# A change to a kernel

A Trainium2 kernel in raw Bass. Each change is traced through the code before it is run; then its result is given, and at the end why.

## The inputs

From the reference program:

~~~python
D_MODEL = 1024
BATCH = 1
SEQ = 512
DEPTH = 2
CHUNK = 64
EPS = 1e-6
N_EVEN = (DEPTH + 1) // 2
N_ODD = DEPTH // 2
A_WIDTH = 512
A_BLOCKS = 8
A_BLOCK = A_WIDTH // A_BLOCKS
CONV_WIDTH = 4
RG_C = 8.0
B_HEADS = 8
B_HEAD_DIM = 64
B_WIDTH = B_HEADS * B_HEAD_DIM
LEFT_CHUNKS = 8
BAND = LEFT_CHUNKS + 1
REL_CLIP = 256
AB_IN = 2 * A_WIDTH + 3 * B_WIDTH
AB_MIX = A_WIDTH + B_WIDTH
C_HEADS = 8
C_DK = 128
C_DV = 128
C_WIDTH = C_HEADS * C_DK
C_IN = 2 * C_HEADS * C_DK + 2 * C_HEADS * C_DV
N_GROUPS = 4
EXPERTS_PER_GROUP = 8
N_EXPERTS = N_GROUPS * EXPERTS_PER_GROUP
TOP_K = 2
D_EXPERT = 512
MOE_BLOCK = 128
kernel_name = "hybrid_rglru_chunkattn_hgrn2_hmoe"
_drawn_inputs = setup_inputs
def setup_inputs(seed: int = 0) -> dict:
    key = jax.random.key(seed)
    ks = jax.random.split(key, 24)
    def nrm(k, shape, scale):
        return jax.random.normal(k, shape, jnp.float32) * scale
    u = jax.random.uniform(ks[11], (N_EVEN, A_WIDTH), jnp.float32, minval=0.9, maxval=0.999)
    log_a = jnp.log(u) / RG_C
    rg_lambda = log_a - jnp.log(-jnp.expm1(log_a))
    return {
        "x": nrm(ks[0], (BATCH, SEQ, D_MODEL), 1.0),
        "norm_mix_g": 1.0 + nrm(ks[1], (DEPTH, D_MODEL), 0.02),
        "norm_ffn_g": 1.0 + nrm(ks[2], (DEPTH, D_MODEL), 0.02),
        "norm_final_g": 1.0 + nrm(ks[3], (D_MODEL,), 0.02),
        "ab_w_in": nrm(ks[4], (N_EVEN, D_MODEL, AB_IN), D_MODEL ** -0.5),
        "ab_conv_w": nrm(ks[5], (N_EVEN, CONV_WIDTH, A_WIDTH), CONV_WIDTH ** -0.5),
        "ab_conv_b": nrm(ks[6], (N_EVEN, A_WIDTH), 0.01),
        "rg_w_a": nrm(ks[7], (N_EVEN, A_BLOCKS, A_BLOCK, A_BLOCK), A_BLOCK ** -0.5),
        "rg_b_a": nrm(ks[8], (N_EVEN, A_WIDTH), 0.01),
        "rg_w_x": nrm(ks[9], (N_EVEN, A_BLOCKS, A_BLOCK, A_BLOCK), A_BLOCK ** -0.5),
        "rg_b_x": nrm(ks[10], (N_EVEN, A_WIDTH), 0.01),
        "rg_lambda": rg_lambda,
        "attn_rel_bias": nrm(ks[12], (N_EVEN, B_HEADS, 2 * REL_CLIP + 1), 0.1),
        "ab_w_out": nrm(ks[13], (N_EVEN, AB_MIX, D_MODEL), AB_MIX ** -0.5),
        "c_w_in": nrm(ks[14], (N_ODD, D_MODEL, C_IN), D_MODEL ** -0.5),
        "c_lb_logits": nrm(ks[15], (N_ODD + 1, C_WIDTH), 0.5),
        "c_norm_g": 1.0 + nrm(ks[16], (N_ODD, C_HEADS * C_DV), 0.02),
        "c_w_out": nrm(ks[17], (N_ODD, C_HEADS * C_DV, D_MODEL), (C_HEADS * C_DV) ** -0.5),
        "moe_router_group": nrm(ks[18], (DEPTH, D_MODEL, N_GROUPS), D_MODEL ** -0.5),
        "moe_router_expert": nrm(ks[19], (DEPTH, D_MODEL, N_EXPERTS), D_MODEL ** -0.5),
        "moe_w_gate": nrm(ks[20], (DEPTH, N_EXPERTS, D_MODEL, D_EXPERT), D_MODEL ** -0.5),
        "moe_w_up": nrm(ks[21], (DEPTH, N_EXPERTS, D_MODEL, D_EXPERT), D_MODEL ** -0.5),
        "moe_w_down": nrm(ks[22], (DEPTH, N_EXPERTS, D_EXPERT, D_MODEL), D_EXPERT ** -0.5),
    }
def setup_inputs(seed=0):
    import zlib
    import numpy as np
    out = dict(_drawn_inputs(seed))
    spreads = {}
    factors = {'norm_final_g': 8.991, 'rg_b_a': 22.563, 'rg_b_x': 5.039, 'c_norm_g': 3.296}
    for name, (base, spread) in spreads.items():
        noise = np.random.default_rng([zlib.crc32(name.encode()), seed]).standard_normal(out[name].shape)
        drawn = base * np.exp(spread * noise) if base else spread * noise
        out[name] = __import__('jax').numpy.asarray(drawn.astype(out[name].dtype))
    for name, factor in factors.items():
        out[name] = (out[name] * factor).astype(out[name].dtype)
    return out
~~~

## The kernel

This version passes the check below. Parts that the changes do not touch are left out, as marked.

~~~python
from contextlib import ExitStack
import numpy as np
import concourse.bass as bass
from concourse import mybir
ALU = mybir.AluOpType
ACT = mybir.ActivationFunctionType
AX = mybir.AxisListType
F32 = mybir.dt.float32
U32 = mybir.dt.uint32
I32 = mybir.dt.int32
P = 128
D = 1024
T = 512
NT = T // P
NC = D // P
# ... lines 16 to 22 left out
NG, NPG = 4, 8
# ... lines 24 to 26 left out
CAP = 56
ROW = 64
# ... lines 29 to 33 left out
PICK = 2
PB = 2
CB = NC // PB
OFF = float(1 << 20)
SLOTS, SLOT = 9, 8 * 512
# ... lines 39 to 44 stand in the diff
    def __init__(self, count):
        self.uses = [0] * count
        self.jobs = {}
    def add(self, job, bank):
        self.jobs[job] = (bank, self.uses[bank])
        self.uses[bank] += 1
class Steps:
    def __init__(self, eng, sem):
        self.eng, self.sem, self.base, self.n = eng, sem, 0, 0
    def then(self, ins):
        self.n += 1
        ins.then_inc(self.sem, 1)
        self.eng.wait_ge(self.sem, self.base + self.n)
def trunk(nc, x, cols, final_g, ab_w_in, rg_w_a, rg_w_x, bias_rev, ab_w_out, c_w_in, c_w_out, router,
          w_gate, w_up, w_down, out):
    with ExitStack() as ctx:
        def sb(name, shape, dt=F32):
            return ctx.enter_context(nc.sbuf_tensor("sb_" + name, shape, dt))
        def sem(name):
            return ctx.enter_context(nc.semaphore(name))
# ... lines 65 to 83 left out
        ring = sb("ring", [P, SLOTS, SLOT])
# ... lines 85 to 93 left out
        gates = sb("gates", [P, 2, NT])
        late = sb("late", [P, 3, NT])
# ... lines 96 to 104 left out
        at, o = {}, 0
# ... lines 106 to 110 left out
        def carve(base, sizes):
            views, pos = {}, 0
            for name, shape in sizes:
                n = int(np.prod(shape))
                v = base[:, pos:pos + n]
                if len(shape) == 2:
                    v = v.rearrange("p (a b) -> p a b", a=shape[0])
                elif len(shape) == 3:
                    v = v.rearrange("p (a b c) -> p a b c", a=shape[0], b=shape[1])
                views[name] = v
                pos += n
            assert pos <= base.shape[1], (pos, base.shape)
            return views
        def slots(first, count):
            return ring[:, first:first + count, :].rearrange("p a b -> p (a b)")
        def chunked(row, c=NC):
            return row.rearrange("p (q c) -> p c q", c=c)
        def half_row(row, nb):
            return row.rearrange("p (c q) -> p c q", c=NC)[:, :, nb * 64:(nb + 1) * 64]
        low, high = work[:, 0:NC * T], work[:, NC * T:]
# ... lines 131 to 136 stand in the diff
                                      ("v", (4, T))]))
        m0.update(carve(slots(3, 3), [("s", (6, T)), ("pt", (4, T))]))
# ... lines 139 to 144 stand in the diff
                               ("st", (2, 3 * P)), ("sq", (T,)), ("rs", (T,))]))
        m1.update(carve(slots(8, 1), [("y", (8, T))]))
        hx = carve(low, [("hT", (NC, P)), ("junk", (D,)), ("sel", (NT, PICK * CAP)), ("M0", (NT, NE)), ("M1", (NT, NE)),
# ... lines 148 to 173 left out
        filled = [sem(f"filled{b}") for b in range(8)]
        drained = [sem(f"drained{b}") for b in range(8)]
        ring_in = [sem(f"ring_in{s}") for s in range(SLOTS)]
        x_in = [sem(f"x_in{t}") for t in range(NT)]
        vec_in, diag_in, router_in, final_in = (sem(n) for n in ("vec_in", "diag_in", "router_in", "final_in"))
        rtab_in, rtab_full, rtab_out, strip_ready = (sem(n) for n in ("rtab_in", "rtab_full", "rtab_out",
                                                                      "strip_ready"))
        strip_in = [sem(f"strip_in{j}") for j in range(4)]
        made, dve_made, diag_zero, eps_made = (sem(n) for n in ("made", "dve_made", "diag_zero", "eps_made"))
        dve_step, pool_step = sem("dve_step"), sem("pool_step")
        lam_in, lam_exp, cl_ready, lb_in, lb_exp = (sem(n) for n in ("lam_in", "lam_exp", "cl_ready", "lb_in",
                                                                     "lb_exp"))
        ss_ready, std_ready, rstd_ready, xh_ready, h_ready = (sem(n) for n in ("ss_ready", "std_ready", "rstd_ready",
                                                                               "xh_ready", "h_ready"))
        out_ready, out_stored = [sem(f"out_ready{t}") for t in range(NT)], sem("out_stored")
        h_made = sem("h_made")
        zero_made, zero_out, attn_zero = sem("zero_made"), sem("zero_out"), sem("attn_zero")
# ... lines 191 to 196 stand in the diff
        (f_ready, kk_ready, lf_ready, b_ready, sgg_ready, e_sub, e_exp, qk_ready, eb_ready, dl_sub, dl_exp, qe_ready,
         kh_ready, osq_ready, rs_ready, y_ready) = (
            sem(n) for n in ("f_ready", "kk_ready", "lf_ready", "b_ready", "sgg_ready", "e_sub", "e_exp", "qk_ready",
                             "eb_ready", "dl_sub", "dl_exp", "qe_ready", "kh_ready", "osq_ready", "rs_ready",
                             "y_ready"))
        (route_in, route_exp, one_hot, sel_ready, slots_hot, table_ready, flag_ready, router_scaled) = (
            sem(n) for n in ("route_in", "route_exp", "one_hot", "sel_ready", "slots_hot", "table_ready",
                             "flag_ready", "router_scaled"))
        ov_done = sem("more_done")
        moving = sem("moving")
        turning = sem("turning")
        silu_ready, half_out = sem("silu_ready"), sem("half_out")
        scattered = [sem(f"scattered{j}") for j in range(2)]
        yrow_in = [sem(f"yrow_in{t}") for t in range(NT)]
        rsum_ready, act_step = sem("rsum_ready"), sem("act_step")
        ov = [{k: sem(f"more{l}_{k}") for k in ("w", "pe", "dve", "act", "idx", "sel", "scatter", "tab", "tabpe",
                                                "step")} for l in range(2)]
        bk = Banks(8)
# ... lines 215 to 223 left out
        def plan_moe(l):
# ... lines 225 to 238 left out
            for e in range(NE):
                if e != 1:
                    bk.add(("gu", l, e), moe_bank(l, 3 if e >= NS and e % 2 else 7))
                bk.add(("ht", l, e), moe_bank(l, 4))
                bk.add(("dn", l, e), moe_bank(l, {NS + 1: 2, NS + 3: 7}.get(e, 5)))
            bk.add(("gt", l), moe_bank(l, 6))
            for t in range(NT):
# ... lines 246 to 260 stand in the diff
                    bk.add(("S", n, z), z)
                if 1 <= n <= NA:
                    bk.add(("T", n - 1, z), 2 + z)
            if n >= 2:
                bk.add(("O", n - 2), 4 + n % 2)
# ... lines 266 to 283 left out
        def wait_full(eng, job):
            b, n = bk.jobs[job]
            eng.wait_ge(filled[b], n + 1)
        def wait_drained(eng, job):
            b, n = bk.jobs[job]
            eng.wait_ge(drained[b], n + 1)
        def drains(ins, job):
            ins.then_inc(drained[bk.jobs[job][0]], 1)
        def bank(job):
            return ps[bk.jobs[job][0]]
        loads = [0] * SLOTS
        w0_in, w1_in, e_in = [], [], []
# ... lines 296 to 303 stand in the diff
                    place(w1_in, (0, 2, 1)[i % 3])
            for e in range(NE):
                e_in.append([])
                for part, s in enumerate(EXPERT_SLOTS[e % 3]):
                    if part < 2:
# ... lines 309 to 312 left out
        def wblock(s, n):
            return ring[:, s, :].rearrange("p (c n) -> p c n", c=n)
        block = ctx.enter_context(nc.Block())
        @block.sync
# ... lines 317 to 335 stand in the diff
            sp.wait_ge(rtab_out, 16)
            def strip(hd):
# ... lines 338 to 348 left out
            row = 2 * NC * (NG + NE)
            width, ffn_at = cols.shape[1], 2 * NC
            for a in range(NC):
                part = slice(16 * a, 16 * a + 16)
                for l in range(2):
                    sp.dma_start(rt[part, l, :, :], bass.AP(
                        tensor=router.tensor, offset=(l * NC + a) * (NG + NE),
                        ap=[[NC * row, 16], [row, NC], [1, NG + NE]])).then_inc(router_in, 16)
# ... lines 357 to 366 stand in the diff
                w, (s, _) = (w_gate, w_up, w_down)[part], e_in[l * NE + e][part]
                sp.dma_start(ring[:, s, :], by_partition(w[l, e:e + 1])).then_inc(ring_in[s], 16)
            def half_load(l, e, part, half):
                w, (s, _), n = (w_gate, w_up, w_down)[part], e_in[l * NE + e][part], SLOT // 2
                sp.dma_start(ring[:, s, half * n:(half + 1) * n],
                             by_partition(w[l, e:e + 1])[:, half * n:(half + 1) * n]
                             ).then_inc(half_in[e, part] if half == 0 and (e, part) in HALVES else ring_in[s], 16)
            def moe_loads(l):
                if l == 0:
# ... lines 376 to 379 left out
                    for part in range(2):
                        wait_full(sp, ("out", l, NT - 1, part))
# ... lines 382 to 489 left out
        def _(pe):
            def opens(job):
                b, n = bk.jobs[job]
                if n > 0:
                    pe.wait_ge(drained[b], n)
                return ps[b]
            def fills(ins, job):
                ins.then_inc(filled[bk.jobs[job][0]], 1)
            def turn_rows(n, tiles=range(NT)):
                for t in tiles:
                    pe.wait_ge(xh_ready, n // 2 * NT + t + 1)
                    src = xh if n == 0 else xh2
# ... lines 502 to 512 left out
            def out_part(l, block, y, t, nb, c):
                s, k = block
                job = ("out", l, t, nb)
                if c == 0:
                    pe.wait_ge(ring_in[s], 16 * k)
                    opens(job)
                mm = nc.tensor.matmul(bank(job)[:], y[:, c, t * P:(t + 1) * P], wblock(s, NC)[:, c, :],
                                      start=(c == 0), stop=(c == NC - 1))
                if c == NC - 1:
                    fills(mm, job)
            def out_proj(l, blocks, y, begun):
                n = 2 * l + 1
                for t in range(NT):
                    for c in range(begun[0][t], NC):
                        out_part(l, blocks[0], y, t, 0, c)
                for t in range(NT):
                    for c in range(begun[1][t], NC):
                        out_part(l, blocks[1], y, t, 1, c)
                        if t > 0 and c == 1:
                            turn_raw(l, t - 1)
                        if t > 0 and c == 3:
                            logits(l, t - 1)
                    if t > 0:
                        positions(l, t - 1)
                pick_first(l, 0, range(0, 4))
                turn_raw(l, NT - 1)
                pick_first(l, 0, range(4, 8))
                logits(l, NT - 1)
                pick_first(l, 1)
                positions(l, NT - 1)
                pick_first(l, 2)
# ... lines 544 to 586 left out
            def pick(l, g, b, steps):
                job, n = ("pick", l, g, b), PICK * CAP
                if steps[0] == 0:
                    pe.wait_ge(sel_ready, (l * (NE // PICK + 3)) + 3 + g + 1)
                    opens(job)
                for i in steps:
                    c, t = i // NT, i % NT
                    mm = halves(bank(job)[:, c * n:(c + 1) * n], h_cols(t, CB * b + c), me["sel"][:, t, 0:n],
# ... lines 595 to 620 stand in the diff
                    for z in range(2):
                        part = slice(64 * z, 64 * z + 64)
                        if a == 0:
                            opens(("S", n, z))
# ... lines 625 to 637 left out
            def values(n):
# ... lines 639 to 650 left out
                                              start=(kt == 0), stop=(kt == i))
                fills(mm, ("O", n))
# ... lines 653 to 669 stand in the diff
                     NA: [(c, 2) for c in range(4)], NA + 1: [(c, 2) for c in range(4, 7)]}
            for n in range(NA + 2):
# ... lines 672 to 675 left out
                for c, t in early.get(n, ()):
                    if c < 4:
# ... lines 678 to 693 stand in the diff
                    for z in range(2):
                        mm = nc.tensor.matmul(dst[64 * z:64 * z + CAP, :], me["xgT"][:, j, c, q * CAP:(q + 1) * CAP],
                                              wblock(slots[z], NC)[:, c, :], start=(c == 0), stop=(c == NC - 1))
# ... lines 697 to 715 left out
                    mm = nc.tensor.matmul(dst[0:CAP, 0:NE], me["A"][:, i // NT, i % NT, :],
                                          me["B"][:, i // NT, i % NT, :], start=(i == 0), stop=(i == 2 * NT - 1))
# ... lines 718 to 843 left out
                        mm = nc.tensor.matmul(bank(("add", l, t, nb))[:], diag[:, k if t == NT - 1 else 2, :],
                                              yrow(t)[:, k, nb * 512:(nb + 1) * 512], start=False, stop=(k == ks[-1]))
# ... lines 846 to 856 left out
                            mm = nc.tensor.matmul(ps[moe_bank(l, 6)][0:CAP, 0:NE], me["A"][:, i // NT, i % NT, :],
                                                  me["B"][:, i // NT, i % NT, :], start=(i == 0), stop=(i == 2 * NT - 1))
# ... lines 859 to 986 left out
        def _(act):
            A = nc.scalar.activation
# ... lines 989 to 1009 left out
            def take_turned(n, t):
                for half in range(2):
                    job = ("xt", n, t, half)
                    wait_full(act, job)
                    for c in range(4):
                        k = half * 4 + c
                        ins = A(xT[:, k, t * P:(t + 1) * P], bank(job)[:, c * P:(c + 1) * P], ACT.Copy,
                                scale=at["mix_g"][:, (n // 2) * NC + k:(n // 2) * NC + k + 1])
# ... lines 1018 to 1026 left out
            def final_rows(t):
# ... lines 1028 to 1030 left out
                A(chunked(xh2[:, t, :])[:, 0:n, :], hg[:, t, :].rearrange("p (c q) -> p c q", c=NC)[:, 0:n, :], ACT.Copy,
                  scale=rstd[:, 4, t:t + 1]).then_inc(out_ready[t], 1)
            def copy_raw(l, t):
                job = ("xt", 2 * l + 1, t, 1)
                wait_full(act, job)
                drains(A(hx["hT"][:, 4:8, :], bank(job)[:].rearrange("p (c t) -> p c t", c=4), ACT.Copy), job)
# ... lines 1037 to 1049 left out
            norm_x()
            act.wait_ge(lam_in, 1)
# ... lines 1052 to 1085 stand in the diff
                    for z in range(2):
                        wait_drained(act, ("S", n, z))
                        A(m0["s"][:, 2 * (n % 3) + z, 0:N], m0["s"][:, 2 * (n % 3) + z, 0:N], ACT.Exp, scale=-1.0,
                          bias=m0["nmx"][:, 2 * n + z:2 * n + z + 1], accum_out=m0["sum"][:, 2 * n + z:2 * n + z + 1]
                          ).then_inc(prob_exp, 1)
                if n >= 1:
                    q = n - 1
                    N = (q % NT + 1) * P
                    for z in range(2):
# ... lines 1095 to 1097 left out
                        drains(A(m0["pt"][:, 2 * (q % 2) + z, 0:N], bank(("T", q, z))[:, 0:N], ACT.Copy), ("T", q, z))
# ... lines 1099 to 1160 left out
            for H in range(HEADS_C + 2):
# ... lines 1162 to 1211 left out
                if new:
# ... lines 1213 to 1219 left out
                    drains(A(m1["sg"][:, H % 2, :], bank(("c", H, 3))[:], ACT.Silu), ("c", H, 3))
# ... lines 1221 to 1223 left out
        def _(pool):
# ... lines 1225 to 1231 left out
            g.memset(m0["wa"], 0.0).then_inc(diag_zero, 1)
            g.memset(m0["wx"], 0.0).then_inc(diag_zero, 1)
# ... lines 1234 to 1242 left out
                   ).then_inc(made, 1)
            g.iota(tokval[:], [[T, 2], [P, NT]], base=1, channel_multiplier=1,
# ... lines 1245 to 1250 stand in the diff
                v = masks[:, L - 1, :].rearrange("p (a b) -> p a b", a=nb)
                st.then(g.memset(masks[:, L - 1, :], 0.0))
# ... lines 1253 to 1256 left out
                ins = g.affine_select(out=w, in_=w, compare_op=ALU.is_gt, fill=0.0, base=m,
                                      pattern=[[2 * m, nb], [0, m]], channel_multiplier=-1)
                if L < LEVELS:
# ... lines 1260 to 1268 stand in the diff
                                            in_=me["rows"][0:CAP, j, :], in_offset=None,
                                            bounds_check=2 * T - 1, oob_is_err=False)
# ... lines 1271 to 1297 left out
            def mix_level(G, L):
                m = P >> L
                nb = T // (2 * m)
                view = lambda t: t.rearrange("p (a b) -> p a b", a=nb)
# ... lines 1302 to 1348 left out
        def _(dve):
# ... lines 1350 to 1354 left out
            def norm_rows(n, t):
                dve.wait_ge(rstd_ready, n * NT + t + 1)
                src, dst = xs[:, t, :], xh[:, t, :]
                if n == 2:
                    src, dst = h[:, t, :].rearrange("p (c q) -> p c q", c=NC), chunked(xh2[:, t, :])
# ... lines 1360 to 1415 left out
            def place_tile(l, t):
# ... lines 1417 to 1422 left out
                for e in range(PICK):
                    ins = select(l, t, e, hx["sel"][:, t, e * CAP:(e + 1) * CAP])
# ... lines 1425 to 1445 left out
            for t in range(NT):
                norm_col(0, t)
                norm_rows(0, t)
                if t == 1:
                    dve.wait_ge(vec_in, 16)
# ... lines 1451 to 1453 left out
            v.memset(m0["xa"][:, :, 0:3], 0.0).then_inc(dve_made, 1)
# ... lines 1455 to 1461 left out
            v.tensor_tensor(lbt[:, 0, :], at["lb0"], lb[:], ALU.subtract).then_inc(lb_in, 1)
            v.tensor_tensor(lbt[:, 1, :], at["lb1"], lb[:], ALU.subtract).then_inc(lb_in, 1)
# ... lines 1464 to 1473 left out
            st.then(v.tensor_scalar(w, lam, 0.0, 0.5, ALU.min, ALU.mult))
# ... lines 1475 to 1483 stand in the diff
                for j in (1, 2, 3):
                    ins = v.scalar_tensor_tensor(out=xc, in0=m0["xa"][:, m, j:j + T], scalar=taps[j], in1=xc,
                                                 op0=ALU.mult, op1=ALU.add)
                    if j < 3:
# ... lines 1488 to 1505 stand in the diff
            v.tensor_tensor(m0["i"], m0["i"], m0["xc"], ALU.mult).then_inc(rg_x, 1)
# ... lines 1507 to 1512 stand in the diff
            dve.wait_ge(gelu_t, 1)
# ... lines 1514 to 1522 stand in the diff
                                   op1=ALU.mult).then_inc(ya_ready, 1)
            for n in range(NA + 3):
                if n < NA:
                    pair, N = n // NT, (n % NT + 1) * P
                    for z in range(2):
# ... lines 1528 to 1535 left out
                        drains(v.tensor_tensor_reduce(m0["s"][:, 2 * (n % 3) + z, 0:N], bank(("S", n, z))[:, 0:N],
# ... lines 1537 to 1564 left out
            def selections(l, g):
                for t in range(NT):
                    for q in range(PICK):
                        ins = select(l, t, g * PICK + q, me["sel"][:, t, q * CAP:(q + 1) * CAP])
                ins.then_inc(sel_ready, 1)
            def slot_lists(l):
# ... lines 1571 to 1576 left out
                for k in range(2):
                    ins = v.tensor_tensor(me["A"][:, k, :, :], iota[:, 0:CAP].unsqueeze(1).broadcast_to([P, NT, CAP]),
# ... lines 1579 to 1594 left out
            def gate_values(l):
                dve.wait_ge(route_exp, l + 1)
                st.then(v.tensor_reduce(top[:, 0, :], ex[:, :, 0:NG], AX.X, ALU.add))
                st.then(v.tensor_scalar(top[:, 1, :], ex[:, :, NG], 1.0, None, ALU.add))
                st.then(v.tensor_tensor(top[:, 0, :], top[:, 0, :], top[:, 1, :], ALU.mult))
                st.then(v.reciprocal(gates[:, 0, :], top[:, 0, :]))
                st.then(v.tensor_tensor(gates[:, 1, :], gates[:, 0, :], ex[:, :, NG], ALU.mult))
# ... lines 1602 to 1680 left out
            def late_selections(l):
                for i in range(2):
                    for t in range(NT):
                        ins = v.tensor_scalar(late_sel[:, t, ROW * i:ROW * i + ROW], iota[:],
# ... lines 1685 to 1687 left out
            def more_blocks(l):
# ... lines 1689 to 1692 left out
                with dve.If(more > 0):
# ... lines 1694 to 1697 left out
                    with dve.Fori(0, per_e) as b:
# ... lines 1699 to 1701 left out
                        for k in range(2):
                            ins = v.tensor_tensor(me["A"][:, k, :, :], iota[:, 0:CAP].unsqueeze(1).broadcast_to([P, NT, CAP]),
# ... lines 1704 to 1930 left out
~~~

## The check

Each version is built for the chip and then run in the instruction-level simulator with its race detector on. The run must end, and the outputs must be finite and agree with the reference within bounds. A version can fail by a data race, a semaphore race, a deadlock, NaN or inf, wrong values, a read of memory that it has not written, or a refusal by the build. The simulator fills memory that was never written with NaN and refuses most reads of bytes that still belong to an earlier tile.

## Change 1, to the kernel above

~~~diff
--- before.py
+++ after.py
@@ -39,6 +39,11 @@
 EXPERT_SLOTS = ((3, 4, 5), (6, 7, 1), (2, 0, 8))
 HALVES = ((NE - 2, 0), (NE - 2, 1), (NE - 1, 0), (NE - 1, 1), (NE - 1, 2))
 GELU_A, GELU_B = 0.044715, 0.7978845608028654
+H2 = T // 2
+KH = NC // 2
+UNITS = 8
+UNIT_OF = {"xa": 0, "ga": 2, "q": 4, "k": 6}
+W_SLOT, V_SLOT = (0, 1, 2, 0, 1, 2, 0, 1), 2
 COLS = [("mix_g", 2 * NC), ("ffn_g", 2 * NC), ("conv_w", 4 * CONV), ("conv_b", 4), ("b_a", 4), ("b_x", 4),
         ("lam", 4), ("lb0", 8), ("lb1", 8), ("norm_g", 8)]
 class Banks:
@@ -131,6 +136,16 @@
         xT = low.rearrange("p (c t) -> p c t", c=NC)
         xh = ring[:, 8, :].rearrange("p (t d) -> p t d", t=NT)
         xs = ring[:, 5, :].rearrange("p (t d) -> p t d", t=NT)
+        def w_raw(u):
+            return ring[:, W_SLOT[u], 0:2048].rearrange("p (c n) -> p c n", c=NC)
+        def w_new(u, i):
+            return ring[:, W_SLOT[u], 2048 + 512 * i:2560 + 512 * i].rearrange("p (c n) -> p c n", c=KH)
+        def w_form(u, form):
+            raw = w_raw(u)
+            return {"11": raw[:, 0:KH, 0:P], "22": raw[:, KH:NC, P:2 * P], "5": raw[:, KH:NC, 0:P],
+                    "2": raw[:, 0:KH, P:2 * P], "1": w_new(u, 0), "6": w_new(u, 1), "7": w_new(u, 2)}[form]
+        def kept_sums(u):
+            return ring[:, W_SLOT[u], 3584:4096].rearrange("p (b t) -> p b t", b=2)
         m0 = carve(slots(6, 2), [("q", (4, T)), ("k", (4, T)), ("strip", (4, T)), ("wa", (4, P)),
                                  ("wx", (4, P)), ("nmx", (32,)), ("sum", (32,)), ("rs", (32,))])
         m0.update(carve(slots(3, 3), [("ga", (4, T)), ("xc", (4, T)), ("r", (4, T)), ("i", (4, T)), ("a", (4, T)),
@@ -139,6 +154,10 @@
         m0.update(carve(slots(8, 1), [("xa", (4, T + 4)), ("spare", (2, T))]))
         m0.update(carve(high, [("y", (8, T))]))
         m0.update(carve(high, [("rtab", (640,))]))
+        m0.update(carve(high[:, 2048:], [("x1", (KH, H2)), ("x6", (KH, H2)), ("u", (2, H2))]))
+        m0["x7"] = m0["spare"].rearrange("p a b -> p (a b)").rearrange("p (c t) -> p c t", c=KH)
+        x_form = {"1": m0["x1"], "6": m0["x6"], "7": m0["x7"], "11": xT[:, 0:KH, 0:H2], "22": xT[:, KH:NC, H2:T],
+                  "3": xT[:, 0:KH, H2:T], "4": xT[:, KH:NC, 0:H2]}
         m1 = carve(slots(6, 2), [("q", (2, T)), ("kk", (2, T)), ("b", (2, T)), ("v", (2, T)), ("sg", (2, T)),
                                  ("e", (2, T)), ("qk", (2, T)), ("attn", (2, T))])
         m1.update(carve(high, [("f", (T,)), ("eb", (T,)), ("qe", (2, T)), ("dl", (3, P)), ("kh", (3, P)),
@@ -191,6 +210,8 @@
         gu_half = sem("gu_half")
         half_in = {(e, part): sem(f"half_in{e}_{part}") for e, part in HALVES}
         late_ready, fin_ready, hg_ready = sem("late_ready"), sem("fin_ready"), [sem(f"hg_ready{t}") for t in range(NT)]
+        v_in = [sem(f"v_in{i}") for i in range(4)]
+        forms_ready, x_formed, u_made = sem("forms_ready"), sem("x_formed"), sem("u_made")
         xc_ready, rg_x, rg_a, rg_t, rg_m2, rg_m, gelu_in, gelu_t, ya_ready = (
             sem(n) for n in ("xc_ready", "rg_x", "rg_a", "rg_t", "rg_m2", "rg_m", "gelu_in", "gelu_t", "ya_ready"))
         prob_exp, prob_ready = sem("prob_exp"), sem("prob_ready")
@@ -246,15 +267,15 @@
                 for nb in range(2):
                     bk.add(("add", l, t, nb), moe_bank(l, ADD_BANKS[t][nb]))
         plan_norm(0)
-        for name, first in (("xa", 0), ("ga", 4), ("q", 0)):
-            for m in range(4):
-                bk.add((name, m), first + m)
         for m in range(4):
-            bk.add(("ra", m), 4 + m % 2)
-            bk.add(("ix", m), 6 + m % 2)
-        for name, first in (("k", 0), ("v", 4)):
-            for m in range(4):
-                bk.add((name, m), first + m)
+            bk.add(("v", m), 4 + m)
+        for u in range(UNITS):
+            for k, job in enumerate(("X", "Y", "Z")):
+                bk.add((job, u), 3 * (u % 2) + k)
+            bk.add(("Y2", u), 3 * (u % 2) + 1)
+        for m in range(4):
+            bk.add(("ra", m), 6)
+            bk.add(("ix", m), 7)
         for n in range(NA + 2):
             for z in range(2):
                 if n < NA:
@@ -296,8 +317,10 @@
         def place(lst, s):
             loads[s] += 1
             lst.append((s, loads[s]))
-        for i in range(7):
-            place(w0_in, i % 3)
+        for u in range(UNITS):
+            place(w0_in, W_SLOT[u])
+        for s in (2, 0):
+            place(w0_in, s)
         for l in range(2):
             if l == 1:
                 for i in range(HEADS_C + 2):
@@ -317,19 +340,24 @@
         def _(sp):
             for t in range(NT):
                 sp.dma_start(xs[:, t, :], x[0, t * P:(t + 1) * P, :]).then_inc(x_in[t], 16)
-            def w0_load(i):
-                s, _ = w0_in[i]
-                src = ab_w_in[0][:, i * 512:(i + 1) * 512] if i < 5 else \
-                    ab_w_out[0][:, (i - 5) * 512:(i - 4) * 512]
-                sp.dma_start(wblock(s, NC), src.rearrange("(c p) n -> p c n", p=P)).then_inc(ring_in[s], 16)
-            w0_load(0)
-            w0_load(1)
+            def unit_load(u):
+                sp.dma_start(w_raw(u), ab_w_in[0][:, u * 256:(u + 1) * 256].rearrange("(c p) n -> p c n", p=P)
+                             ).then_inc(ring_in[W_SLOT[u]], 16)
+            def out_load(nb):
+                s, _ = w0_in[UNITS + nb]
+                sp.dma_start(wblock(s, NC), ab_w_out[0][:, nb * 512:(nb + 1) * 512].rearrange("(c p) n -> p c n", p=P)
+                             ).then_inc(ring_in[s], 16)
+            for i in range(4):
+                sp.dma_start(wblock(V_SLOT, NC)[:, 2 * i:2 * i + 2, :],
+                             ab_w_in[0][256 * i:256 * i + 256, 2048:2560].rearrange("(c p) n -> p c n", p=P)
+                             ).then_inc(v_in[i], 16)
+            unit_load(0)
+            unit_load(1)
             sp.wait_ge(diag_zero, 2)
             for dst, src in ((m0["wa"], rg_w_a), (m0["wx"], rg_w_x)):
                 for par in range(2):
                     sp.dma_start(dst[64 * par:64 * par + 64, :, 64 * par:64 * par + 64],
                                  src[0, par::2].rearrange("n c d -> c n d")).then_inc(diag_in, 16)
-            w0_load(2)
             sp.dma_start(m0["rtab"][0:HEADS_B, 255:639], bias_rev[:, 0:384]).then_inc(rtab_in, 16)
             sp.wait_ge(rtab_full, 2)
             sp.dma_start(bias_d, m0["rtab"][0:HEADS_B, :]).then_inc(rtab_out, 16)
@@ -357,10 +385,15 @@
                     sp.dma_start(fg[part, l, :], bass.AP(
                         tensor=cols.tensor, offset=ffn_at + l * NC + a,
                         ap=[[NC * width, 16], [width, NC]]), allow_slow_non_contiguous=True).then_inc(router_in, 16)
-            last_of = [("xa", 3), ("ga", 3), ("q", 3), ("k", 3), ("v", 3)]
-            for i in range(3, 7):
-                wait_full(sp, last_of[i - 3])
-                w0_load(i)
+            for m in range(4):
+                wait_full(sp, ("v", m))
+            unit_load(2)
+            for u in range(3, UNITS):
+                wait_full(sp, ("Z", u - 3))
+                unit_load(u)
+            for nb in range(2):
+                wait_drained(sp, ("Y2", UNITS - 3 + nb))
+                out_load(nb)
             for hd in range(4, HEADS_B):
                 strip(hd)
             def weight_load(l, e, part):
@@ -595,26 +628,57 @@
                                 i == 0, i == CB * NT - 1)
                 if steps[-1] == CB * NT - 1:
                     fills(mm, job)
-            def proj0(i, name):
-                s, k = w0_in[i]
-                pe.wait_ge(ring_in[s], 16 * k)
-                w = wblock(s, NC)
-                for m in range(4):
-                    job = (name, m)
-                    dst = opens(job)
-                    for c in range(NC):
-                        if name == "v":
-                            a, b = xT[:, c, m * P:(m + 1) * P], w[:, c, :]
-                        else:
-                            a, b = w[:, c, m * P:(m + 1) * P], xT[:, c, :]
-                        mm = nc.tensor.matmul(dst[:], a, b, start=(c == 0), stop=(c == NC - 1))
-                    fills(mm, job)
+            def project_values():
+                for i in range(4):
+                    pe.wait_ge(v_in[i], 16)
+                    for m in range(4):
+                        job = ("v", m)
+                        if i == 0:
+                            opens(job)
+                        for c in (2 * i, 2 * i + 1):
+                            mm = nc.tensor.matmul(bank(job)[:], xT[:, c, m * P:(m + 1) * P], wblock(V_SLOT, NC)[:, c, :],
+                                                  start=(c == 0), stop=(c == NC - 1))
+                        if i == 3:
+                            fills(mm, job)
+            def product(dst, u, w, b, start, stop, late=False):
+                for c in range(KH):
+                    mm = nc.tensor.matmul(dst, w_form(u, w)[:, c, :], x_form[b][:, c, :], start=(start and c == 0),
+                                          stop=(stop and c == KH - 1), skip_group_check=late)
+                return mm
+            def unit_main(u, first=True, rest=True):
+                if first:
+                    s, k = w0_in[u]
+                    pe.wait_ge(ring_in[s], 16 * k)
+                    X = opens(("X", u))
+                    pe.wait_ge(forms_ready, 5 * u + 2)
+                    product(X[:, 0:H2], u, "5", "22", True, False)
+                    pe.wait_ge(forms_ready, 5 * u + 4)
+                    fills(product(X[:, H2:T], u, "2", "11", False, True), ("X", u))
+                if rest:
+                    if u == 0:
+                        pe.wait_ge(x_formed, 5)
+                    Y = opens(("Y", u))
+                    product(Y[:, 0:H2], u, "11", "3", True, False)
+                    fills(product(Y[:, H2:T], u, "22", "4", False, True), ("Y", u))
+                    Z = opens(("Z", u))
+                    pe.wait_ge(forms_ready, 5 * u + 5)
+                    fills(product(Z[:, 0:H2], u, "1", "1", True, True), ("Z", u))
+            def unit_late(u):
+                Y = opens(("Y2", u))
+                product(Y[:, 0:H2], u, "6", "6", False, False, True)
+                fills(product(Y[:, H2:T], u, "7", "7", False, True, True), ("Y2", u))
+            def gates(m):
+                if m == 0:
+                    pe.wait_ge(diag_in, 64)
+                pe.wait_ge(xc_ready, m + 1)
+                for name, w in (("ra", m0["wa"]), ("ix", m0["wx"])):
+                    dst = opens((name, m))
+                    fills(nc.tensor.matmul(dst[:], w[:, m, :], m0["xc"][:, m, :], start=True, stop=True), (name, m))
             def scores(n):
                 pair, i = n // NT, n % NT
-                if n == 0:
-                    for m in range(4):
-                        wait_drained(pe, ("q", m))
-                        wait_drained(pe, ("k", m))
+                if n % (2 * NT) == 0:
+                    for name in ("q", "k"):
+                        wait_drained(pe, ("Y2", UNIT_OF[name] + n // (2 * NT)))
                 N = (i + 1) * P
                 cuts = [0, N] if N < 3 * P else [0, N // 2, N]
                 for a, b in zip(cuts, cuts[1:]):
@@ -653,17 +717,22 @@
             pe.wait_ge(made, 1)
             turn_rows(0)
             xT_ready(0)
-            proj0(0, "xa")
-            proj0(1, "ga")
-            proj0(2, "q")
-            pe.wait_ge(diag_in, 64)
-            for m in range(4):
-                pe.wait_ge(xc_ready, m + 1)
-                for name, w in (("ra", m0["wa"]), ("ix", m0["wx"])):
-                    dst = opens((name, m))
-                    fills(nc.tensor.matmul(dst[:], w[:, m, :], m0["xc"][:, m, :], start=True, stop=True), (name, m))
-            proj0(3, "k")
-            proj0(4, "v")
+            project_values()
+            unit_main(0)
+            for u in range(1, 4):
+                unit_main(u)
+                unit_late(u - 1)
+            gates(0)
+            unit_main(4, rest=False)
+            gates(1)
+            unit_main(4, first=False)
+            gates(2)
+            unit_late(3)
+            gates(3)
+            for u in range(5, UNITS):
+                unit_main(u)
+                unit_late(u - 1)
+            unit_late(UNITS - 1)
             scores(0)
             early = {0: [(0, 0), (0, 1)], 1: [(1, 0), (1, 1)], 2: [(2, 0)], 3: [(2, 1)], 4: [(3, 0)], 5: [(3, 1)],
                      6: [(4, 0)], 7: [(4, 1)], 9: [(5, 0)], 10: [(5, 1)], 12: [(6, 0)], 13: [(6, 1)],
@@ -678,16 +747,16 @@
                         pe.wait_ge(ya_ready, 1)
                     else:
                         wait_drained(pe, ("O", (c - 4) * NT + t))
-                    out_part(0, w0_in[5], m0["y"], t, 0, c)
+                    out_part(0, w0_in[UNITS], m0["y"], t, 0, c)
                 if n >= 2:
                     values(n - 2)
             wait_drained(pe, ("O", NA - 2))
             for t in range(NT - 1):
-                out_part(0, w0_in[5], m0["y"], t, 0, NC - 1)
+                out_part(0, w0_in[UNITS], m0["y"], t, 0, NC - 1)
             for c in range(NC - 1):
-                out_part(0, w0_in[5], m0["y"], NT - 1, 0, c)
+                out_part(0, w0_in[UNITS], m0["y"], NT - 1, 0, c)
             wait_drained(pe, ("O", NA - 1))
-            out_proj(0, w0_in[5:7], m0["y"], ([NC, NC, NC, NC - 1], [0, 0, 0, 0]))
+            out_proj(0, w0_in[UNITS:UNITS + 2], m0["y"], ([NC, NC, NC, NC - 1], [0, 0, 0, 0]))
             def gate_up(l, slots, j, q, cs=range(NC), k=7):
                 dst = ps[moe_bank(l, k)]
                 for c in cs:
@@ -1052,34 +1121,39 @@
             A(lamt[:, 1, :], lamt[:, 0, :], ACT.Exp, scale=-1.0).then_inc(lam_exp, 1)
             act.wait_ge(lb_in, 2)
             A(lbt[:, 2:4, :], lbt[:, 0:2, :], ACT.Exp).then_inc(lb_exp, 1)
+            act.wait_ge(h_made, NT)
             for m in range(4):
-                wait_full(act, ("xa", m))
-                drains(A(m0["xa"][:, m, 3:3 + T], bank(("xa", m))[:], ACT.Copy), ("xa", m))
-            for m in range(4):
-                wait_full(act, ("ga", m))
-                drains(A(m0["ga"][:, m, :], bank(("ga", m))[:], ACT.Copy), ("ga", m))
-            for m in range(4):
+                wait_full(act, ("v", m))
+                drains(A(m0["v"][:, m, :], bank(("v", m))[:], ACT.Copy), ("v", m))
+            def keep_sums(u):
+                job = ("X", u)
+                wait_full(act, job)
+                drains(A(kept_sums(u), bank(job)[:].rearrange("p (b t) -> p b t", b=2), ACT.Copy,
+                         scale=0.125 if u // 2 * 2 == UNIT_OF["q"] else 1.0), job)
+            def gate_values(m):
                 for name, dst, b in (("ra", "r", "b_a"), ("ix", "i", "b_x")):
                     wait_full(act, (name, m))
                     drains(A(m0[dst][:, m, :], bank((name, m))[:], ACT.Sigmoid, bias=at[b][:, m:m + 1]), (name, m))
-            act.wait_ge(h_made, NT)
+            for u in range(4):
+                keep_sums(u)
+            gate_values(0)
+            keep_sums(4)
+            for m in range(1, 4):
+                gate_values(m)
             act.wait_ge(cl_ready, 2)
             for m in range(4):
                 wait_drained(act, ("ra", m))
                 A(m0["a"][:, m, :], m0["r"][:, m, :], ACT.Exp, scale=cl[:, 0, m:m + 1]).then_inc(rg_a, 1)
             act.wait_ge(rg_a, 4)
+            keep_sums(5)
             for m in range(4):
                 A(m0["r"][:, m, :], m0["r"][:, m, :], ACT.Tanh, scale=cl[:, 1, m:m + 1]).then_inc(rg_t, 1)
             act.wait_ge(gelu_in, 1)
             A(m0["xa"][:, :, 0:T], m0["xa"][:, :, 0:T], ACT.Tanh, scale=GELU_B).then_inc(gelu_t, 1)
-            for m in range(4):
-                wait_full(act, ("k", m))
-                drains(A(m0["k"][:, m, :], bank(("k", m))[:], ACT.Copy), ("k", m))
+            keep_sums(6)
             act.wait_ge(rg_m2, 1)
             A(m0["xc"], m0["xc"], ACT.Sqrt).then_inc(rg_m, 1)
-            for m in range(4):
-                wait_full(act, ("v", m))
-                drains(A(m0["v"][:, m, :], bank(("v", m))[:], ACT.Copy), ("v", m))
+            keep_sums(7)
             for n in range(NA + 1):
                 if n < NA:
                     N = (n % NT + 1) * P
@@ -1245,6 +1319,24 @@
                    allow_small_or_imprecise_dtypes=True).then_inc(made, 1)
             st.then(g.memset(keep, 1.0))
             g.memset(keep.rearrange("p (a b) -> p a b", a=NT)[:, :, 0:1], 0.0).then_inc(made, 1)
+            for t in range(NT):
+                pool.wait_ge(x_in[t], 16)
+                g.tensor_copy(h[:, t, :].rearrange("p (c q) -> p c q", c=NC), chunked(xs[:, t, :])).then_inc(h_made, 1)
+            def unit_forms(u):
+                slot, n = w0_in[u]
+                pool.wait_ge(ring_in[slot], 16 * n)
+                if u >= 3:
+                    wait_full(pool, ("Y2", u - 3))
+                f = lambda form: w_form(u, form)
+                g.tensor_tensor(f("7"), f("5"), f("22"), ALU.add).then_inc(forms_ready, 1)
+                pool.wait_ge(forms_ready, 5 * u + 1)
+                g.tensor_tensor(f("5"), f("5"), f("11"), ALU.add).then_inc(forms_ready, 1)
+                g.tensor_tensor(f("6"), f("2"), f("11"), ALU.add).then_inc(forms_ready, 1)
+                pool.wait_ge(forms_ready, 5 * u + 3)
+                g.tensor_tensor(f("2"), f("2"), f("22"), ALU.add).then_inc(forms_ready, 1)
+                g.tensor_tensor(f("1"), f("11"), f("22"), ALU.subtract).then_inc(forms_ready, 1)
+            unit_forms(0)
+            unit_forms(1)
             for L in range(1, LEVELS + 1):
                 m = P >> L
                 nb = P // (2 * m)
@@ -1260,9 +1352,8 @@
                     st.then(ins)
                 else:
                     ins.then_inc(made, 1)
-            for t in range(NT):
-                pool.wait_ge(x_in[t], 16)
-                g.tensor_copy(h[:, t, :].rearrange("p (c q) -> p c q", c=NC), chunked(xs[:, t, :])).then_inc(h_made, 1)
+            for u in range(2, UNITS):
+                unit_forms(u)
             def scatter_rows(l, j, idx):
                 pool.sem_inc(moving, 1)
                 return g.indirect_dma_start(out=y_d[l], out_offset=bass.IndirectOffsetOnAxis(ap=idx, axis=0),
@@ -1475,9 +1566,69 @@
             st.then(v.tensor_tensor(acc, w, acc, ALU.subtract))
             v.tensor_scalar(cl[:, 0, :], acc, 16.0, None, ALU.mult).then_inc(cl_ready, 1)
             v.tensor_scalar(cl[:, 1, :], acc, -16.0, None, ALU.mult).then_inc(cl_ready, 1)
-            dve.wait_ge(dve_made, 1)
+            dve.wait_ge(vec_in, 16)
+            for t in range(NT):
+                for half in range(2):
+                    wait_drained(dve, ("xt", 0, t, half))
+            B11, B12 = xT[:, 0:KH, 0:H2], xT[:, 0:KH, H2:T]
+            B21, B22 = xT[:, KH:NC, 0:H2], xT[:, KH:NC, H2:T]
+            v.scalar_tensor_tensor(out=m0["x6"], in0=B11, scalar=-1.0, in1=B12, op0=ALU.mult, op1=ALU.subtract
+                                   ).then_inc(x_formed, 1)
+            v.scalar_tensor_tensor(out=m0["x7"], in0=B21, scalar=-1.0, in1=B22, op0=ALU.mult, op1=ALU.subtract
+                                   ).then_inc(x_formed, 1)
+            v.tensor_tensor(m0["x1"], B11, B22, ALU.add).then_inc(x_formed, 1)
             for m in range(4):
-                wait_drained(dve, ("xa", m))
+                wait_full(dve, ("v", m))
+            dve.wait_ge(x_formed, 3)
+            v.tensor_tensor(B12, B12, B22, ALU.subtract).then_inc(x_formed, 1)
+            v.tensor_tensor(B21, B21, B11, ALU.subtract).then_inc(x_formed, 1)
+            def two(row):
+                return row.rearrange("p (b t) -> p b t", b=2)
+            def unit_out(u):
+                first = 2 * (u % 2)
+                if u < 2:
+                    xa = ring[:, 8, :]
+                    o = first * (T + 4) + 3
+                    mid = two(xa[:, o + H2:o + H2 + 2 * (H2 + 4)])[:, :, 0:H2]
+                    ends = two(xa[:, o:o + 2 * (T + 4 + H2)])[:, ::-1, 0:H2]
+                    return mid, ends
+                dst = m0[{1: "ga", 2: "q", 3: "k"}[u // 2]][:, first:first + 2, :].rearrange("p a t -> p (a t)")
+                if u // 2 == 2:
+                    tiles = dst.rearrange("p (b i t) -> p b i t", b=4, i=2)
+                    return tiles[:, 1:3, :, ::-1], tiles[:, ::-3, :, ::-1]
+                blocks = dst.rearrange("p (b t) -> p b t", b=4)
+                return blocks[:, 1:3, :], blocks[:, ::-3, :]
+            def like(u, view):
+                return view.rearrange("p b (i t) -> p b i t", i=2) if u // 2 == 2 else view
+            def unit_mid(u):
+                job = ("Y", u)
+                wait_drained(dve, ("X", u))
+                wait_full(dve, job)
+                drains(v.scalar_tensor_tensor(out=unit_out(u)[0], in0=like(u, two(bank(job)[:])),
+                                              scalar=0.125 if u // 2 == 2 else 1.0, in1=like(u, kept_sums(u)),
+                                              op0=ALU.mult, op1=ALU.add), job)
+            def unit_rest(u):
+                job, sc = ("Z", u), 0.125 if u // 2 == 2 else 1.0
+                wait_full(dve, job)
+                v.scalar_tensor_tensor(out=m0["u"][:, 0, :], in0=bank(job)[:, 0:H2], scalar=-sc,
+                                       in1=kept_sums(u)[:, 1, :], op0=ALU.mult, op1=ALU.subtract).then_inc(u_made, 1)
+                ins = v.scalar_tensor_tensor(out=m0["u"][:, 1, :], in0=bank(job)[:, 0:H2], scalar=sc,
+                                             in1=kept_sums(u)[:, 0, :], op0=ALU.mult, op1=ALU.subtract)
+                drains(ins, job)
+            def unit_ends(u):
+                job, sc = ("Y2", u), -0.125 if u // 2 == 2 else -1.0
+                wait_full(dve, job)
+                wait_drained(dve, ("Z", u))
+                dve.wait_ge(u_made, u + 1)
+                drains(v.scalar_tensor_tensor(out=unit_out(u)[1], in0=like(u, two(bank(job)[:])), scalar=sc,
+                                              in1=like(u, m0["u"]), op0=ALU.mult, op1=ALU.add), job)
+            def unit_steps(u):
+                unit_mid(u)
+                if u > 0:
+                    unit_ends(u - 1)
+                unit_rest(u)
+            def convolve(m):
+                wait_drained(dve, ("Y2", m // 2))
                 xc = m0["xc"][:, m, :]
                 taps = [at["conv_w"][:, 4 * m + j:4 * m + j + 1] for j in range(CONV)]
                 st.then(v.tensor_scalar(xc, m0["xa"][:, m, 0:T], taps[0], at["conv_b"][:, m:m + 1], ALU.mult, ALU.add))
@@ -1488,18 +1639,23 @@
                         st.then(ins)
                     else:
                         ins.then_inc(xc_ready, 1)
+            dve.wait_ge(dve_made, 1)
+            for u in range(3):
+                unit_steps(u)
+            convolve(0)
+            convolve(1)
+            unit_steps(3)
+            convolve(2)
+            convolve(3)
+            unit_steps(4)
             dve.wait_ge(xc_ready, 4)
             ga, gx = m0["ga"], m0["xa"][:, :, 0:T]
-            for m in range(4):
-                wait_drained(dve, ("ga", m))
+            for u in (2, 3):
+                wait_drained(dve, ("Y2", u))
             st.then(v.tensor_tensor(gx, ga, ga, ALU.mult))
             st.then(v.tensor_scalar(gx, gx, GELU_A, 1.0, ALU.mult, ALU.add))
             v.tensor_tensor(gx, gx, ga, ALU.mult).then_inc(gelu_in, 1)
-            for m in range(4):
-                job = ("q", m)
-                wait_full(dve, job)
-                drains(v.tensor_scalar(m0["q"][:, m, :].rearrange("p (i t) -> p i t", i=NT)[:, :, ::-1],
-                                       bank(job)[:].rearrange("p (i t) -> p i t", i=NT), 0.125, None, ALU.mult), job)
+            unit_steps(5)
             for m in range(4):
                 wait_drained(dve, ("ix", m))
                 wait_drained(dve, ("ra", m))
@@ -1507,6 +1663,7 @@
             dve.wait_ge(rg_a, 4)
             dve.wait_ge(rg_x, 1)
             st.then(v.tensor_tensor(m0["xc"], m0["a"], m0["a"], ALU.mult))
+            unit_steps(6)
             dve.wait_ge(rg_t, 4)
             v.scalar_tensor_tensor(out=m0["xc"], in0=m0["xc"], scalar=1.0, in1=m0["r"], op0=ALU.add, op1=ALU.mult
                                    ).then_inc(rg_m2, 1)
@@ -1514,9 +1671,11 @@
             st.then(v.scalar_tensor_tensor(out=gx, in0=gx, scalar=1.0, in1=ga, op0=ALU.add, op1=ALU.mult))
             dve.wait_ge(rg_m, 1)
             st.then(v.tensor_tensor(m0["i"], m0["i"], m0["xc"], ALU.mult))
+            unit_steps(7)
             for m in range(4):
                 st.then(v.tensor_tensor_scan(m0["r"][:, m, :], m0["a"][:, m, :], m0["i"][:, m, :], 0.0,
                                              ALU.mult, ALU.add))
+            unit_ends(7)
             dve.wait_ge(rtab_out, 16)
             dve.wait_ge(zero_out, 32)
             v.scalar_tensor_tensor(out=m0["y"][:, 0:4, :], in0=gx, scalar=0.5, in1=m0["r"], op0=ALU.mult,
~~~

### Trace

1. Hunks in order.
   - Constants: `H2`=256, `KH`=4, `UNITS`=8, `W_SLOT`, `V_SLOT`=2.
   - Views: weight forms in ring slots 0 to 2. `x1`, `x6` and `u` lie in `high[:, 2048:]`, and `x7` takes the bytes of `spare`.
   - Semaphores: `v_in`, `forms_ready`, `x_formed`, `u_made`.
   - Bank plan: v on banks 4 to 7, X/Y/Z/Y2 on `3*(u%2)+k`, ra on 6, ix on 7.
   - SP: loads of 256 columns per unit, then two output loads.
   - PE: `project_values`, `unit_main`, `unit_late`, `gates`. ACT: `keep_sums`. Pool: `unit_forms`, with the h copies moved up. DVE: x forms and `unit_mid/rest/ends`.

2. Is the algebra right? Let A11, A12, A21, A22 be the weight blocks.
   - X0=(A11+A12)B22 and X1=(A21+A22)B11. Y0=A11(B12-B22) and Y1=A22(B21-B11).
   - The middle blocks are Y0+X0=A11B12+A12B22 and Y1+X1=A21B11+A22B21, both right.
   - Z=(A11-A22)(B11+B22). Y2 adds -(A21+A11)(B11+B12) and -(A12+A22)(B21+B22).
   - Block 3 is -Y2_0-Z-X1 and expands to A21B12+A22B22. Block 0 is -Y2_1+Z-X0 and expands to A11B11+A12B21.
   - The `::-3` order (3, then 0) matches `u[0]`, `u[1]`. The 0.125 reaches X, Y, Z and Y2 for units 4 and 5. Values agree.

3. Do the views fit?
   - `x1`+`x6`+`u` = 1024+1024+512 = 2560 after 2048, so 4608 floats. The printed m1 carve of `high` sums to 512+512+1024+384+384+768+512+512 = 4608, so the new views fit.
   - A slot holds raw 0:2048, forms 2048:3584 and sums 3584:4096.
   - For unit 1 of xa, o=2*516+3=1035, and the last end block is 1807:2063. `spare` starts at 2064, so `x7` is untouched.
   - The memset and DMA behind `zero_out` are left out, so their overlap with `x1` cannot be judged.

4. Is PSUM accumulation legal?
   - `X[:, 0:H2]` starts with start=True, which clears the bank's bits. The second half has start=False and overwrites where bits are clear, as the Trainium skill's PSUM page states.
   - Y2 uses start=False in the same bank after Y has been drained. The bits remain set, so it adds.
   - Between Y(u) and Y2(u) only unit u+1 runs, on the other three banks. The late products set `skip_group_check`.
   - The vector instructions read one PSUM input each.

5. Are weights overwritten early?
   - Unit 3 enters slot 0 after Z(0) is full. PE had waited `forms_ready` 5 before Z(0), so the Pool reads are done too.
   - Forms 6 and 7 of slot 0 are rewritten after `wait_full(pool, ("Y2", 0))`.
   - `keep_sums(3)` writes where `unit_rest(0)` read. Z(2) opens on the drain by `unit_rest(0)`, and X(3) follows on PE, so that is ordered.
   - The output loads wait for Y2(5) and Y2(6) drained, which covers slots 2 and 0. The next load into slot 1 after unit 7 has its waits in lines left out.

6. Does it deadlock?
   - DVE runs steps 0, 1, 2, convolve 0 and 1, steps 3, convolve 2 and 3, steps 4. PE runs main 0; main 1, late 0; main 2, late 1; main 3, late 2; gates 0.
   - late(0) needs mid(0), and Y(2) needs ends(0). Both are reachable. gates(0) needs convolve(0), which needs only ends(0) and units up to 2.
   - X(4) then frees `keep_sums(4)`, and `gate_values(1)` frees gates(2). Y(4) needs ends(2) from steps(3), which needs Y(3), already issued.
   - At the tail, mid(7) needs `keep_sums(7)`, which follows `rg_m2` from DVE after steps(6). ends(7) needs late(7), which needs mid(7). There is no cycle.

7. Are x forms ordered? `x6` and `x7` read B12 and B21 before those are replaced. `dve.wait_ge(x_formed, 3)` and the waits on v full close both the DVE and the PE readers. PE waits for `x_formed` 5 before Y(0).

8. Pool: form 7 reads 5, and `pool.wait_ge(forms_ready, 5 * u + 1)` precedes the overwrite of 5. Form 6 reads 2, and the wait for 5u+3 precedes the overwrite of 2. These are same-engine write-after-read pairs, each with a wait.

9. Does the single buffer `m0["u"]` get the same care?
   - `unit_rest(u)` writes both halves and `unit_ends(u)` reads them. The read after write is closed by `wait_drained(dve, ("Z", u))` and `dve.wait_ge(u_made, u + 1)`.
   - The reverse direction is in `unit_steps(1)`: mid(1), ends(0), rest(1). ends(0) reads `u` as `in1` and increments `drained` of bank 1.
   - rest(1) waits only for `wait_full(dve, ("Z", 1))` and then writes `u[:, 0, :]`. PE fills Z(1) in main(1), before it even issues late(0), so that wait says nothing about ends(0). No wait on Y2(0) drained stands between.
   - The same holds for u=2 up to 7. For u=7 the read is ends(6) and the write is rest(7), with only Z(7) waited.

10. Does another wait order that pair? mid(u) comes before ends(u-1), so its waits are too early. DVE queue order is strict, but the Trainium skill's VectorE page says the drain does not make a same-engine read-after-write safe. It gives no assurance for this reverse case.
    - The kernel waits explicitly for that case elsewhere. `act.wait_ge(rg_a, 4)` stands before Tanh overwrites `r`, which ACT's own Exp read. `dve.wait_ge(xc_ready, 4)` stands before `gx` overwrites `xa`. `dve.wait_ge(rg_x, 1)` stands before `xc` is rewritten.
    - This pair alone has none. Whether the detector counts queue order for it is not printed.

11. Operand legality: the q form of `unit_ends` writes `tiles[:, ::-3, :, ::-1]` with steps -768, 128 and -1. These are three free dims that do not merge, in a `scalar_tensor_tensor`. The printed uses elsewhere have at most two after merging. The Trainium skill does not say, in the text at hand, how many that instruction carries, so a refusal remains possible.

12. Weighing: algebra, banks, weight reuse and progress close. The unguarded reuse of `u`, first at ends(0) then rest(1), is present on every schedule and is the likeliest report. The three-dim output is second, and unseen zero-fill lines third. A pass would rest on DVE queue order being accepted for that pair. The forecast is a data race on `u`, with moderate confidence.

Verdict before the run: it fails with a data race (chance of passing: 45 in 100).

### Result

The version was refused by the build.

~~~text
AssertionError: scalar_tensor_tensor: out lowers to [[36864, 128], [-768, 2], [128, 2], [-1, 128]], which has 3 free dimensions of more than one element; the compiler back end takes at most two besides the partition dimension (contiguous dimensions merge: slice or rearrange the operand so that they do, or issue one scalar_tensor_tensor per outer index) (the compiler back end: "ScalarTensorTensor instruction requires 2D or 3D inputs")
  line 1439, in trunk: @block.vector
  line 1658, in _: unit_steps(5)
  line 1628, in unit_steps: unit_ends(u - 1)
  line 1623, in unit_ends: drains(v.scalar_tensor_tensor(out=unit_out(u)[1], in0=like(u, two(bank(job)[:])), scalar=sc,
~~~

## Trying a fix

Step 11 found it: in `unit_ends(4)`, reached from `unit_steps(5)`, the output steps -768, 128 and -1 cannot merge, three free dimensions against two allowed. Units 4 and 5 need one instruction per outer block. The patch also adds the wait that step 9 misses before `m0["u"]` is rewritten.

~~~diff
--- before.py
+++ after.py
@@ -1611,4 +1611,6 @@
                 job, sc = ("Z", u), 0.125 if u // 2 == 2 else 1.0
                 wait_full(dve, job)
+                if u > 0:
+                    wait_drained(dve, ("Y2", u - 1))
                 v.scalar_tensor_tensor(out=m0["u"][:, 0, :], in0=bank(job)[:, 0:H2], scalar=-sc,
                                        in1=kept_sums(u)[:, 1, :], op0=ALU.mult, op1=ALU.subtract).then_inc(u_made, 1)
@@ -1621,6 +1623,9 @@
                 wait_drained(dve, ("Z", u))
                 dve.wait_ge(u_made, u + 1)
-                drains(v.scalar_tensor_tensor(out=unit_out(u)[1], in0=like(u, two(bank(job)[:])), scalar=sc,
-                                              in1=like(u, m0["u"]), op0=ALU.mult, op1=ALU.add), job)
+                views = (unit_out(u)[1], like(u, two(bank(job)[:])), like(u, m0["u"]))
+                groups = [tuple(w[:, b, :, :] for w in views) for b in range(2)] if u // 2 == 2 else [views]
+                for dst, late_sum, kept in groups:
+                    ins = v.scalar_tensor_tensor(out=dst, in0=late_sum, scalar=sc, in1=kept, op0=ALU.mult, op1=ALU.add)
+                drains(ins, job)
             def unit_steps(u):
                 unit_mid(u)
~~~

Each q instruction now writes steps 128 and -1 only, two free dimensions, with block 3 paired with `u[0]` and block 0 with `u[1]` as before. The drain stays one increment, on the last instruction, so the counts hold. The new wait counts an increment that DVE has already queued, so it cannot deadlock. The risk is a fault the refusal hid: the omitted zero-fill lines, or the PSUM accumulation. A pass is somewhat more likely than not. Chance of passing: 66 in 100.

The patched version passed the check.

The run confirms that the split operand builds and that the whole version passes in the simulator; the patched version was not run on a chip. The patch cures the fault: the same elements are written. It adds one instruction for the ends of each of units 4 and 5, and `unit_rest(u)` now waits for `unit_ends(u - 1)`. No run tested the added wait alone. "the wait that step 9 misses" means the wait that step 9 found absent.

## Why change 1 failed

The rule comes from the build's message: an operand of `scalar_tensor_tensor` may keep at most two free dimensions of more than one element after merging, and two entries merge only if the outer step equals the inner step times the inner count. Before the change, q was written by a `tensor_scalar` for one `m` at a time, so its reversed view had only the tile and column dimensions. The added wait in `unit_rest` has nothing to do with this message.

On a chip. The build refuses this version, so no program exists and nothing reaches a chip.

The trace in hindsight. Step 11 reached the exact operand, then left a refusal as "possible", and step 12 ranked it below the race on `u`. A refusal at build comes before any simulated race, so it needed settling first. Step 11 also did not contrast the two q slices: the middle one, `tiles[:, 1:3, :, ::-1]`, merges to two free dimensions because 256 = 128 × 2, and the ends do not.

Step 9's missing wait is real in the code: `unit_rest(u)` rewrites `u` with nothing waiting for `unit_ends(u - 1)`. The patched version adds `wait_drained(dve, ("Y2", u - 1))`. Whether the detector would report the pair without it was not run.

Step 4 said only unit u+1 runs between Y(u) and Y2(u). That is false for u from 1 on: `unit_late(u - 1)` runs there too, on the other parity's Y bank, and for u = 7 no unit u+1 exists. For u = 3, `gates(0)` to `gates(2)` run as well, on banks 6 and 7. None of these touches the Y bank of unit u, so its conclusion stands.

To carry over. When a change gives a `scalar_tensor_tensor` a reversed or skipping view, write out each operand's [step, count] list, merge what merges, and count the free dimensions of more than one element for every branch of the view helper; more than two is refused at build, ahead of any race.
